# A change to a kernel

A Trainium2 kernel in Tile. Each change is traced through the code before it is run; then its result is given, and at the end why.

## The inputs

From the reference program:

~~~python
D_MODEL = 1024
BATCH = 1
SEQ = 512
DEPTH = 2
PLE_DIM = 256
ROPE_THETA = 10000.0
NORM_EPS = 1e-6
Q_BLOCK = 128
RET_WIDTH = D_MODEL // 2
RET_HEADS = 8
RET_HEAD_DIM = RET_WIDTH // RET_HEADS
RET_CHUNK = 128
S5_WIDTH = D_MODEL - RET_WIDTH
S5_GROUP = 16
S5_GROUPS = S5_WIDTH // S5_GROUP
S5_STATE = 64
EVEN_IN_WIDTH = 4 * RET_WIDTH + S5_WIDTH
MIX_WIDTH = RET_WIDTH + S5_WIDTH
DIFF_HEADS = 8
DIFF_QK_DIM = 64
DIFF_V_DIM = 2 * DIFF_QK_DIM
DIFF_QK_WIDTH = DIFF_HEADS * 2 * DIFF_QK_DIM
DIFF_WIDTH = DIFF_HEADS * DIFF_V_DIM
DIFF_IN_WIDTH = 2 * DIFF_QK_WIDTH + DIFF_WIDTH
FFN_HIDDEN = -(-8 * D_MODEL // (3 * 256)) * 256
N_EVEN = (DEPTH + 1) // 2
N_ODD = DEPTH // 2
kernel_name = "hybrid_retention_s5_diffattn_block"
_first_inputs = setup_inputs
_narrow_inputs = setup_inputs
~~~

The reference program's inputs, by name, type and shape:

~~~text
x: float32 [1, 512, 1024]
p: float32 [2, 1, 512, 256]
norm_mix: float32 [2, 1024]
norm_ffn: float32 [2, 1024]
norm_ple: float32 [2, 1024]
ret_s5_w_in: float32 [1, 1024, 2560]
ret_s5_w_out: float32 [1, 1024, 1024]
s5_lambda_re: float32 [1, 32, 64]
s5_lambda_im: float32 [1, 32, 64]
s5_b_re: float32 [1, 32, 64, 16]
s5_b_im: float32 [1, 32, 64, 16]
s5_c_re: float32 [1, 32, 16, 64]
s5_c_im: float32 [1, 32, 16, 64]
s5_d: float32 [1, 32, 16]
s5_log_step: float32 [1, 32]
s5_w_glu: float32 [1, 512, 512]
diff_w_qkv: float32 [1, 1024, 3072]
diff_w_o: float32 [1, 1024, 1024]
diff_lambda_q1: float32 [1, 64]
diff_lambda_k1: float32 [1, 64]
diff_lambda_q2: float32 [1, 64]
diff_lambda_k2: float32 [1, 64]
diff_subln: float32 [1, 128]
ffn_w_gate: float32 [2, 1024, 2816]
ffn_w_up: float32 [2, 1024, 2816]
ffn_w_down: float32 [2, 2816, 1024]
ple_w_proj: float32 [2, 256, 1024]
ple_w_gate: float32 [2, 1024, 1024]
final_norm: float32 [1024]
~~~

## The kernel

This version passes the check below.

~~~python
import math
from contextlib import ExitStack
import numpy as np
import concourse.bass as bass
from concourse import mybir
from concourse._compat import with_exitstack
F32 = mybir.dt.float32
F32R = mybir.dt.float32r
I32 = mybir.dt.int32
AF = mybir.ActivationFunctionType
ALU = mybir.AluOpType
AX = mybir.AxisListType.X
PSUM = bass.MemoryType.PSUM
DRAM = bass.MemoryType.DRAM
P = 128
D = 1024
S = 512
NT = S // P
KD = D // P
FH = 2816
NFT = FH // P
FA = 12
EPS = 1e-6
MAGIC = 12582912.0
TWO_PI = 2.0 * math.pi
INV_2PI = float(np.float32(1.0 / TWO_PI))
SIN_SCALE = 6.283185
LAMBDA_INIT = 0.8 - 0.6 * math.exp(-0.3)
NEG = -1.0e30
def _chop(x, bits):
    m, e = math.frexp(x)
    return math.ldexp(math.floor(m * 2 ** bits) / 2 ** bits, e)
C1 = _chop(TWO_PI, 11)
C2 = _chop(TWO_PI - C1, 11)
C3 = TWO_PI - C1 - C2
C23 = TWO_PI - C1
LOG2E = math.log2(math.e)
LN2A = _chop(math.log(2.0), 15)
LN2B = math.log(2.0) - LN2A
CONST0 = {}
_off = 0
for _n, _w in (("ident", 128), ("cos", 256), ("sin", 256), ("ones", 128)):
    CONST0[_n] = (_off, _w)
    _off += _w
CONST0_W = _off
CONST1 = {}
_off = 0
for _n, _w in (("gv", 32), ("go", 32), ("tri", 128), ("kvec", 17), ("offs", 34), ("nvec", 64),
               ("sgn", 1), ("eye16", 16), ("lre", 32), ("lim", 32), ("lst", 32), ("dsk", 32)):
    CONST1[_n] = (_off, _w)
    _off += _w
CONST1_W = _off
@with_exitstack
def trunk(ctx: ExitStack, tc, A, out, stop=None, tap=None):
    nc = tc.nc
    V, G, AC, PE, SP = nc.vector, nc.gpsimd, nc.scalar, nc.tensor, nc.sync
    cpool = ctx.enter_context(tc.tile_pool(name="cpool", bufs=1))
    wpool = ctx.enter_context(tc.tile_pool(name="wpool", bufs=5))
    rpool = ctx.enter_context(tc.tile_pool(name="rpool", bufs=3))
    hpool = ctx.enter_context(tc.tile_pool(name="hpool", bufs=1))
    spool = ctx.enter_context(tc.tile_pool(name="spool", bufs=3))
    psum = ctx.enter_context(tc.tile_pool(name="psum", bufs=1, space=PSUM))
    rings = {}
    def banks(**tags):
        rings.clear()
        n = 0
        for tag, w in tags.items():
            rings[tag] = [n, w, 0]
            n += w
    def f(t):
        return t.bitcast(F32)
    def bank(tag="mm"):
        r = rings[tag]
        n = f"b{(r[0] + r[2] % r[1]) // 2}"
        r[2] += 1
        return psum.tile([P, 512], F32, tag=n, name=n, bufs=2)
    def split(hi, lo, src, hi_eng=AC, lo_eng=V):
        if hi_eng is AC:
            AC.copy(out=hi, in_=src)
        else:
            hi_eng.tensor_copy(out=hi, in_=src)
        lo_eng.tensor_tensor(out=lo, in0=src, in1=f(hi), op=ALU.subtract)
    on_pool = [0]
    def wload(ap, lo_eng=V, parts=1):
        if on_pool[0] > 0:
            on_pool[0] -= 1
            lo_eng = G
        raw = rpool.tile([P, 1024], F32, tag="raw", name="raw")
        hi = wpool.tile([P, 1024], F32R, tag="whi", name="whi")
        lo = wpool.tile([P, 1024], F32R, tag="wlo", name="wlo")
        w = 1024 // parts
        for i in range(parts):
            cs = slice(i * w, (i + 1) * w)
            SP.dma_start(out=raw[:, cs], in_=ap[:, cs])
            split(hi[:, cs], lo[:, cs], raw[:, cs], lo_eng=lo_eng)
        return hi, lo
    def mm3(o, sh, sl, mh, ml, start, stop):
        PE.matmul(o, lhsT=sh, rhs=mh, start=start, stop=False)
        PE.matmul(o, lhsT=sh, rhs=ml, start=False, stop=False)
        PE.matmul(o, lhsT=sl, rhs=mh, start=False, stop=stop)
    def rsqrt_eps(dst, src, w):
        G.tensor_tensor(out=dst, in0=src, in1=mhalf[:, :w], op=ALU.pow)
    c0 = cpool.tile([P, CONST0_W], F32, name="c0")
    def k0(n):
        o, w = CONST0[n]
        return c0[:, o:o + w]
    ident = k0("ident")
    ones = k0("ones")
    cosT = k0("cos").rearrange("p (t d) -> p t d", t=NT)
    sinT = k0("sin").rearrange("p (t d) -> p t d", t=NT)
    mhalf = cpool.tile([P, 32], F32, name="mhalf")
    V.memset(mhalf, -0.5)
    hold = []
    ss = hpool.tile([P, 8, NT, 2], F32, name="ss")
    rst = hpool.tile([P, 8, NT], F32, name="rst")
    xh = hpool.tile([P, KD, S], F32R, name="xh")
    xl = hpool.tile([P, KD, S], F32R, name="xl")
    def sumsq(i, t, c):
        junk = spool.tile([P, 512], F32, tag="junk", name="junk", bufs=1)
        AC.activation(junk, hold[0][:, t, c * 512:(c + 1) * 512], AF.Square, scale=1.0 / 32.0,
                      accum_out=ss[:, i, t, c:c + 1])
    def rstd_of(i, t):
        m = spool.tile([P, 1], F32, tag="ms", name="ms")
        V.tensor_scalar(out=m, in0=ss[:, i, t, 0:1], scalar1=ss[:, i, t, 1:2], scalar2=EPS,
                        op0=ALU.add, op1=ALU.add)
        rsqrt_eps(rst[:, i, t:t + 1], m, 1)
    def open_norm(i):
        st = ExitStack()
        pool = st.enter_context(tc.tile_pool(name=f"norm{i}", bufs=1, side="left", reuse_waits="tile"))
        gain = pool.tile([P, D], F32, tag="gain", name="gain")
        SP.dma_start(out=gain, in_=A["gains"][i])
        def scaled(t):
            rstd_of(i, t)
            y = pool.tile([P, D], F32, tag="y", name="y", bufs=2)
            for c in range(2):
                cs = slice(c * 512, (c + 1) * 512)
                V.scalar_tensor_tensor(out=y[:, cs], in0=hold[0][:, t, cs], scalar=rst[:, i, t:t + 1], in1=gain[:, cs],
                                       op0=ALU.mult, op1=ALU.mult)
            return y
        def norm_t(t):
            y = scaled(t)
            for c in range(2):
                b = bank("tr")
                for j in range(4):
                    k = 4 * c + j
                    PE.transpose(out=b[:, j * P:(j + 1) * P], in_=y[:, k * P:(k + 1) * P], identity=ident)
                bv = b.rearrange("p (j n) -> p j n", j=4)
                split(xh[:, 4 * c:4 * c + 4, t * P:(t + 1) * P], xl[:, 4 * c:4 * c + 4, t * P:(t + 1) * P], bv)
        def out_t(t):
            y = scaled(t)
            SP.dma_start(out=out[t * P:(t + 1) * P, :], in_=y)
        norms.append(st)
        return norm_t if i < 5 else out_t
    norms = []
    def close_norm():
        norms.pop().close()
    def gemm_parts(xh, xl, pieces, kpp, evac, k0=0, lo_engs=(V,), last=(), ring="mm"):
        w = [wload(a, lo_engs[i % len(lo_engs)]) for i, a in enumerate(pieces)]
        wk = []
        for (hi, lo), n in zip(w, kpp):
            for j in range(n):
                wk.append((hi[:, j * 512:(j + 1) * 512], lo[:, j * 512:(j + 1) * 512]))
        n = len(wk)
        order = [k for k in range(n) if k not in last] + list(last)
        def part(t):
            b = bank(ring)
            for i, k in enumerate(order):
                mm3(b, xh[:, k0 + k, t * P:(t + 1) * P], xl[:, k0 + k, t * P:(t + 1) * P],
                    wk[k][0], wk[k][1], i == 0, i == n - 1)
            evac(t, b)
        def all_k():
            bs = [bank() for t in range(NT)]
            for k in range(n):
                for t in range(NT):
                    mm3(bs[t], xh[:, k0 + k, t * P:(t + 1) * P], xl[:, k0 + k, t * P:(t + 1) * P],
                        wk[k][0], wk[k][1], k == 0, k == n - 1)
            for t in range(NT):
                evac(t, bs[t])
        return part, all_k
    def gemm_nat(xh, xl, pieces, kpp, evac, t_outer=True, k0=0, lo_engs=(V,), last=(), ring="mm"):
        part, all_k = gemm_parts(xh, xl, pieces, kpp, evac, k0, lo_engs, last, ring)
        if t_outer:
            for t in range(NT):
                part(t)
        else:
            all_k()
    def rotary(dst, b, t, scalar, pool, bufs=2):
        t1 = pool.tile([P, 512], F32, tag="rt1", name="rt1", bufs=bufs)
        t2 = pool.tile([P, 512], F32, tag="rt2", name="rt2")
        bv = b.rearrange("p (g d) -> p g d", d=64)
        cb = cosT[:, t:t + 1, :].to_broadcast([P, 8, 64])
        s0 = sinT[:, t:t + 1, 0:32].to_broadcast([P, 8, 32])
        s1 = sinT[:, t:t + 1, 32:64].to_broadcast([P, 8, 32])
        t1v = t1.rearrange("p (g d) -> p g d", d=64)
        t2v = t2.rearrange("p (g d) -> p g d", d=64)
        V.scalar_tensor_tensor(out=t1v, in0=bv, scalar=scalar, in1=cb, op0=ALU.mult, op1=ALU.mult)
        V.scalar_tensor_tensor(out=t2v[:, :, 0:32], in0=bv[:, :, 32:64], scalar=scalar, in1=s0, op0=ALU.mult, op1=ALU.mult)
        V.scalar_tensor_tensor(out=t2v[:, :, 32:64], in0=bv[:, :, 0:32], scalar=scalar, in1=s1, op0=ALU.mult, op1=ALU.mult)
        G.tensor_tensor(out=dst, in0=t1, in1=t2, op=ALU.add)
    def residual_evac(i, c, do_sq=True, after=None):
        def ev(t, b):
            hs = hold[0][:, t, c * 512:(c + 1) * 512]
            V.tensor_tensor(out=hs, in0=b, in1=hs, op=ALU.add)
            if do_sq:
                sumsq(i, t, c)
            if after is not None:
                after(t)
        return ev
    def finish():
        ov = out.rearrange("(t p) d -> p t d", p=P)
        for t in range(NT):
            SP.dma_start(out=ov[:, t, :], in_=hold[0][:, t, :])
    dr = ctx.enter_context(tc.tile_pool(name="dr", bufs=1, space=DRAM))
    pjd = [dr.tile([NT, P, D], F32, name=f"pj{L}") for L in range(2)]
    def lazy(mk):
        parts = []
        def go(t):
            if not parts:
                parts.append(mk())
            parts[0](t)
        return [lambda t=t: go(t) for t in range(NT)]
    def ple_proj(L):
        def mk():
            ph, pl_ = wload(A["pT"][L])
            w = [wload(A["ple_proj"][L, c]) for c in range(2)]
            def part(t):
                pj = rpool.tile([P, 1024], F32, tag="raw", name="raw")
                for c in range(2):
                    b = bank()
                    for k in range(2):
                        ks = slice(k * 512 + t * P, k * 512 + (t + 1) * P)
                        ws = slice(k * 512, (k + 1) * 512)
                        mm3(b, ph[:, ks], pl_[:, ks], w[c][0][:, ws], w[c][1][:, ws], k == 0, k == 1)
                    AC.copy(out=pj[:, c * 512:(c + 1) * 512], in_=b)
                SP.dma_start(out=pjd[L][t], in_=pj)
            return part
        return lazy(mk)
    def mixer0():
        banks(mm=4, tr=2, sx=2)
        l0 = ExitStack()
        pl = l0.enter_context(tc.tile_pool(name="l0", bufs=1, side="right"))
        c1 = pl.tile([P, CONST1_W], F32, name="c1")
        def k1(n):
            o, w = CONST1[n]
            return c1[:, o:o + w]
        g0c = pl.tile([P, KD], F32, name="g0c")
        AC.copy(out=rst[:, 0, 0:1], in_=mhalf[:, 0:1])
        AC.dma_start(out=g0c, in_=A["g0c"])
        wu = []
        acc = pl.tile([P, 512], F32, tag="rt2", name="rt2")
        for pc in range(4):
            raw = rpool.tile([P, 1024], F32, tag="raw", name="raw")
            parts = 2 if pc == 0 else 1
            if parts == 1:
                SP.dma_start(out=raw, in_=A["xT"][pc])
            for j in range(2):
                k = 2 * pc + j
                rs = raw[:, j * 512:(j + 1) * 512]
                if parts == 2:
                    SP.dma_start(out=rs, in_=A["xT"][pc][:, j * 512:(j + 1) * 512])
                AC.activation(xh[:, k, :], rs, AF.Copy, scale=g0c[:, k:k + 1])
                V.scalar_tensor_tensor(out=xl[:, k, :], in0=rs, scalar=g0c[:, k:k + 1], in1=f(xh[:, k, :]),
                                       op0=ALU.mult, op1=ALU.subtract)
                if k == 0:
                    AC.activation(acc, rs, AF.Square, scale=1.0 / 32.0)
                else:
                    sq = pl.tile([P, 512], F32, tag="rt1", name="rt1", bufs=2)
                    AC.activation(sq, rs, AF.Square, scale=1.0 / 32.0)
                    G.tensor_tensor(out=acc, in0=acc, in1=sq, op=ALU.add)
            wu.append(wload(A["w_in"][4, pc], parts=parts))
            if pc == 0:
                SP.dma_start(out=c0, in_=A["const0"])
                SP.dma_start(out=c1, in_=A["const1"])
        sb0 = bank("sx")
        for t in range(NT):
            PE.matmul(sb0[:, t:t + 1], lhsT=acc[:, t * P:(t + 1) * P], rhs=ones[:, 0:1], start=True, stop=True)
        ms0 = spool.tile([P, NT], F32, tag="ms0", name="ms0", bufs=1)
        V.tensor_scalar(out=ms0, in0=sb0[:, 0:NT], scalar1=EPS, scalar2=None, op0=ALU.add)
        r0 = rst[:, 7, :]
        rsqrt_eps(r0, ms0, NT)
        rb = bank("sx")
        dg = pl.tile([P, NT, P], F32, tag="rt1", name="rt1", bufs=2)
        V.tensor_tensor(out=dg, in0=ident.unsqueeze(1).to_broadcast([P, NT, P]),
                        in1=r0.unsqueeze(2).to_broadcast([P, NT, P]), op=ALU.mult)
        PE.matmul(rb, lhsT=ones, rhs=dg.rearrange("p t x -> p (t x)"), start=True, stop=True)
        rbc = pl.tile([P, 512], F32, tag="rq", name="rq", bufs=2)
        AC.copy(out=rbc, in_=rb)
        ub = [bank() for _ in range(4)]
        for k in range(KD):
            whi, wlo = wu[k // 2]
            for ft in range(4):
                cs = slice((k % 2) * 512 + ft * P, (k % 2) * 512 + (ft + 1) * P)
                mm3(ub[ft], whi[:, cs], wlo[:, cs], xh[:, k, :], xl[:, k, :], k == 0, k == KD - 1)
        qT = pl.tile([P, 4, S], F32, name="qT")
        kT = pl.tile([P, 4, S], F32, name="kT")
        vh = pl.tile([P, NT, 512], F32R, name="vh")
        vl = pl.tile([P, NT, 512], F32R, name="vl")
        su = dr.tile([4, 8, 8, 16, 64], F32, name="su")
        sy = dr.tile([4, 8, 16, 8, 64], F32, name="sy")
        gs = pl.tile([P, NT, 512], F32, name="gs")
        def part0(c):
            return gemm_parts(xh, xl, [A["w_in"][c, i] for i in range(4)], [2] * 4,
                              lambda t, b: evs[c](t, b), lo_engs=(V, G))[0]
        parts = [part0(0)]
        s5 = ExitStack()
        sp = s5.enter_context(tc.tile_pool(name="s5", bufs=1, side="right"))
        for ft in range(4):
            uT = sp.tile([P, 8, 64], F32, tag=("Z", "X", "AT", "KK")[ft], name="uT")
            V.tensor_tensor(out=uT.rearrange("p j n -> p n j"), in0=ub[ft].rearrange("p (n j) -> p n j", j=8),
                            in1=rbc.rearrange("p (n j) -> p n j", j=8), op=ALU.mult)
            SP.dma_start(out=su[ft].rearrange("j g c n -> (g c) j n"), in_=uT)
        tsl = lambda n, w=32, bufs=1: sp.tile([P, w], F32, tag=n, name=n, bufs=bufs)
        lre, lim = k1("lre"), k1("lim")
        TT = lambda e, o, a, b, op: e.tensor_tensor(out=o, in0=a, in1=b, op=op)
        dl, a_, rd = tsl("dl"), tsl("a_"), tsl("rd")
        xs, xn, xr, xp = tsl("xs"), tsl("xn"), tsl("xr"), tsl("xp")
        xi = sp.tile([P, 32], I32, name="xi")
        def exp32(dst, src):
            V.tensor_scalar(out=xs, in0=src, scalar1=-87.0, scalar2=88.0, op0=ALU.max, op1=ALU.min)
            V.tensor_scalar(out=xn, in0=xs, scalar1=LOG2E, scalar2=None, op0=ALU.mult)
            V.tensor_scalar(out=xn, in0=xn, scalar1=MAGIC, scalar2=MAGIC, op0=ALU.add, op1=ALU.subtract)
            V.scalar_tensor_tensor(out=xr, in0=xn, scalar=-LN2A, in1=xs, op0=ALU.mult, op1=ALU.add)
            V.scalar_tensor_tensor(out=xr, in0=xn, scalar=-LN2B, in1=xr, op0=ALU.mult, op1=ALU.add)
            V.tensor_scalar(out=xp, in0=xr, scalar1=1.0 / math.factorial(8), scalar2=None, op0=ALU.mult)
            for i in range(7, 0, -1):
                V.scalar_tensor_tensor(out=xp, in0=xp, scalar=1.0 / math.factorial(i), in1=xr, op0=ALU.add, op1=ALU.mult)
            V.tensor_scalar(out=xp, in0=xp, scalar1=1.0, scalar2=None, op0=ALU.add)
            V.tensor_scalar(out=xi, in0=xn, scalar1=127.0, scalar2=8388608.0, op0=ALU.add, op1=ALU.mult)
            V.tensor_tensor(out=dst, in0=xp, in1=xi.bitcast(F32), op=ALU.mult)
        exp32(dl, k1("lst"))
        TT(V, a_, lim, dl, ALU.mult)
        TT(V, rd, lre, dl, ALU.mult)
        n1, r_ = tsl("n1"), tsl("r_")
        V.tensor_scalar(out=n1, in0=a_, scalar1=INV_2PI, scalar2=None, op0=ALU.mult)
        V.tensor_scalar(out=n1, in0=n1, scalar1=MAGIC, scalar2=MAGIC, op0=ALU.add, op1=ALU.subtract)
        V.scalar_tensor_tensor(out=r_, in0=n1, scalar=-C1, in1=a_, op0=ALU.mult, op1=ALU.add)
        V.scalar_tensor_tensor(out=r_, in0=n1, scalar=-C2, in1=r_, op0=ALU.mult, op1=ALU.add)
        V.scalar_tensor_tensor(out=r_, in0=n1, scalar=-C3, in1=r_, op0=ALU.mult, op1=ALU.add)
        bh = sp.tile([P, 32], F32R, name="bh")
        bl = tsl("bl")
        V.tensor_scalar(out=bh, in0=r_, scalar1=INV_2PI, scalar2=None, op0=ALU.mult)
        V.scalar_tensor_tensor(out=bl, in0=f(bh), scalar=-C1, in1=r_, op0=ALU.mult, op1=ALU.add)
        V.scalar_tensor_tensor(out=bl, in0=f(bh), scalar=-C23, in1=bl, op0=ALU.mult, op1=ALU.add)
        V.tensor_scalar(out=bl, in0=bl, scalar1=INV_2PI, scalar2=None, op0=ALU.mult)
        def frac(dst, tmp, eng=V):
            V.tensor_scalar(out=tmp, in0=dst, scalar1=MAGIC, scalar2=MAGIC, op0=ALU.add, op1=ALU.subtract)
            eng.tensor_tensor(out=dst, in0=dst, in1=tmp, op=ALU.subtract)
        kv = k1("kvec")
        mag = sp.tile([P, 17, 32], F32, tag="mag", name="mag")
        ph = sp.tile([P, 17, 32], F32, tag="tmp2", name="tmp2")
        tmpA = sp.tile([P, 1152], F32, tag="tmp", name="tmp")
        LM = sp.tile([P, 2, 17, 32], F32, tag="LM", name="LM")
        kvb = kv.unsqueeze(2).to_broadcast([P, 17, 32])
        def gb(x):
            return x.unsqueeze(1).to_broadcast([P, 17, 32])
        V.memset(mag[:, 0:1], 1.0)
        V.memset(mag[:, 16:17], 1.0)
        exp32(mag[:, 1], rd)
        for i in range(2, 9):
            TT(V, mag[:, i], mag[:, i // 2], mag[:, i - i // 2], ALU.mult)
        for i in range(1, 8):
            V.tensor_copy(out=mag[:, 16 - i], in_=mag[:, i])
        t17 = tmpA[:, 0:544].rearrange("p (k g) -> p k g", k=17)
        TT(G, ph, gb(f(bh)), kvb, ALU.mult)
        frac(ph, t17, G)
        TT(G, t17, gb(bl), kvb, ALU.mult)
        TT(G, ph, ph, t17, ALU.add)
        offs = k1("offs").rearrange("p (v k) -> p v k", v=2)
        for v in range(2):
            TT(G, LM[:, v], ph, offs[:, v].unsqueeze(2).to_broadcast([P, 17, 32]), ALU.add)
            frac(LM[:, v], t17, G)
        cs1 = sp.tile([P, 2, 32], F32, name="cs1")
        cst = sp.tile([P, 2, 32], F32, name="cst")
        V.tensor_copy(out=cs1[:, 1], in_=ph[:, 1])
        V.tensor_scalar(out=cs1[:, 0], in0=ph[:, 1], scalar1=0.25, scalar2=None, op0=ALU.add)
        frac(cs1, cst)
        AC.activation(LM, LM, AF.Sin, scale=SIN_SCALE)
        AC.activation(cs1, cs1, AF.Sin, scale=SIN_SCALE)
        for v in range(2):
            TT(G, LM[:, v], LM[:, v], mag, ALU.mult)
        TT(V, cs1, cs1, mag[:, 1:2, :].to_broadcast([P, 2, 32]), ALU.mult)
        num = tsl("num")
        V.tensor_scalar(out=num, in0=cs1[:, 0], scalar1=1.0, scalar2=None, op0=ALU.subtract)
        d1, d2, rden = tsl("d1"), tsl("d2"), tsl("rden")
        TT(V, d1, lre, lre, ALU.mult)
        TT(V, d2, lim, lim, ALU.mult)
        TT(V, d1, d1, d2, ALU.add)
        V.reciprocal(out=rden, in_=d1)
        cre, cim = tsl("cre"), tsl("cim")
        TT(V, cre, num, lre, ALU.mult)
        TT(V, d1, cs1[:, 1], lim, ALU.mult)
        TT(V, cre, cre, d1, ALU.add)
        TT(V, cre, cre, rden, ALU.mult)
        TT(V, cim, cs1[:, 1], lre, ALU.mult)
        TT(V, d2, num, lim, ALU.mult)
        TT(V, cim, cim, d2, ALU.subtract)
        TT(V, cim, cim, rden, ALU.mult)
        dI = sp.tile([P, 32, 16], F32, tag="dI", name="dI")[0:16]
        TT(V, dI, k1("dsk")[0:16].unsqueeze(2).to_broadcast([16, 32, 16]),
           k1("eye16")[0:16].unsqueeze(1).to_broadcast([16, 32, 16]), ALU.mult)
        Tms = [sp.tile([P, 8, P], F32, tag=f"Tm{i}", name=f"Tm{i}") for i in range(2)]
        for Tm in Tms:
            G.memset(Tm, 0.0)
        nvb = k1("nvec").unsqueeze(1).to_broadcast([P, 8, 64])
        sgn = k1("sgn")
        def s5_slice(ft):
            gsl = slice(8 * ft, 8 * ft + 8)
            Tm = Tms[ft % 2]
            U = sp.tile([P, 8, 64], F32, tag="U", name="U")
            for j in range(8):
                SP.dma_start(out=U[j * 16:(j + 1) * 16], in_=su[ft, j].rearrange("g c n -> c g n"))
            bc = sp.tile([P, 4, 128], F32, tag="bc", name="bc")
            SP.dma_start(out=bc, in_=A["s5bc"][ft])
            BA = sp.tile([P, 8, 16], F32, tag="BA", name="BA")
            BB = sp.tile([P, 8, 16], F32, tag="BB", name="BB")
            Bc = sp.tile([P, 8, 16], F32, tag="Bc", name="Bc")
            tb = sp.tile([P, 8, 16], F32, tag="tb", name="tb")
            bre, bim, cre_, cim_ = (bc[:, i].rearrange("p (g c) -> p g c", c=16) for i in range(4))
            crb = cre[:, gsl].unsqueeze(2).to_broadcast([P, 8, 16])
            cib = cim[:, gsl].unsqueeze(2).to_broadcast([P, 8, 16])
            TT(G, BA, bre, crb, ALU.mult)
            TT(G, tb, bim, cib, ALU.mult)
            TT(G, BA, BA, tb, ALU.subtract)
            TT(G, BB, bim, crb, ALU.mult)
            TT(G, tb, bre, cib, ALU.mult)
            TT(G, BB, BB, tb, ALU.add)
            G.tensor_copy(out=Bc[0:64], in_=BA[0:64])
            G.tensor_copy(out=Bc[64:128], in_=BB[64:128])
            Am = sp.tile([P, 8, P], F32, tag="Am", name="Am")
            tm = sp.tile([P, 1152], F32, tag="tmp", name="tmp")
            Av = Am.rearrange("p g (j c) -> p g j c", c=16)
            tv = tm[:, 0:1024].rearrange("p (g j c) -> p g j c", g=8, c=16)
            def cb(x, n):
                return x.unsqueeze(2).to_broadcast([P, 8, n, 16])
            def lb(v, a, n):
                return LM[:, v, a:a + n, gsl].rearrange("p k g -> p g k").unsqueeze(3).to_broadcast([P, 8, n, 16])
            TT(G, Av, cb(BA, 8), lb(0, 9, 8), ALU.mult)
            TT(G, tv, cb(BB, 8), lb(1, 9, 8), ALU.mult)
            TT(G, Am.rearrange("p g x -> p (g x)"), Am.rearrange("p g x -> p (g x)"), tm[:, 0:1024], ALU.add)
            AT = sp.tile([P, 8, P], F32, tag="AT", name="AT")
            for hf in range(2):
                b = bank("tr")
                for j in range(4):
                    PE.transpose(out=b[:, j * P:(j + 1) * P], in_=Am[:, 4 * hf + j], identity=ident)
                AC.copy(out=AT[:, 4 * hf:4 * hf + 4].rearrange("p g x -> p (g x)"), in_=b)
            W9 = sp.tile([P, 8, 144], F32, tag="W9", name="W9", bufs=2)
            tm2 = sp.tile([P, 1152], F32, tag="tmp2", name="tmp2")
            Wv = W9.rearrange("p g (k c) -> p g k c", c=16)
            t2v = tm2.rearrange("p (g k c) -> p g k c", g=8, c=16)
            TT(V, Wv, cb(cre_, 9), lb(0, 0, 9), ALU.mult)
            TT(V, t2v, cb(cim_, 9), lb(1, 0, 9), ALU.mult)
            TT(V, W9.rearrange("p g x -> p (g x)"), W9.rearrange("p g x -> p (g x)"), tm2, ALU.add)
            for hf in range(2):
                KK = sp.tile([P, 4, P], F32, tag="KK", name="KK")[0:16]
                b = bank("sx")
                for j in range(4):
                    g = 4 * hf + j
                    PE.matmul(b[0:16, j * P:(j + 1) * P], lhsT=Bc[:, g], rhs=W9[:, g, 0:128], start=True, stop=True)
                bv = b[0:16].rearrange("c (g x) -> c g x", g=4)
                V.tensor_tensor(out=KK[:, :, 0:16], in0=bv[:, :, 0:16],
                                in1=dI[:, 8 * ft + 4 * hf:8 * ft + 4 * hf + 4], op=ALU.add)
                AC.copy(out=KK[:, :, 16:128], in_=bv[:, :, 16:128])
                for j in range(8):
                    SP.dma_start(out=Tm[j * 16:(j + 1) * 16, 4 * hf:4 * hf + 4, j * 16:128], in_=KK[:, :, 0:128 - 16 * j])
            E = sp.tile([P, 2, 8, 64], F32, tag="E", name="E")
            te = sp.tile([P, 8, 64], F32, tag="T2", name="T2")
            bhb = f(bh)[:, gsl].unsqueeze(2).to_broadcast([P, 8, 64])
            blb = bl[:, gsl].unsqueeze(2).to_broadcast([P, 8, 64])
            TT(V, E[:, 1], bhb, nvb, ALU.mult)
            frac(E[:, 1], te)
            TT(V, te, blb, nvb, ALU.mult)
            TT(V, E[:, 1], E[:, 1], te, ALU.add)
            V.tensor_scalar(out=E[:, 0], in0=E[:, 1], scalar1=0.25, scalar2=None, op0=ALU.add)
            frac(E[:, 0], te)
            frac(E[:, 1], te)
            AC.activation(E[:, 0], E[:, 0], AF.Sin, scale=SIN_SCALE)
            AC.activation(E[:, 1], E[:, 1], AF.Sin, scale=sgn)
            vb = bank("sx")
            for g in range(8):
                PE.matmul(vb[:, g * 64:(g + 1) * 64], lhsT=AT[:, g], rhs=U[:, g], start=True, stop=True)
            T1 = sp.tile([P, 512], F32, tag="T1", name="T1")
            T2 = sp.tile([P, 512], F32, tag="T2", name="T2")
            Z = sp.tile([P, 512], F32, tag="Z", name="Z")
            Ec = E[:, 0].rearrange("p g n -> p (g n)")
            Es = E[:, 1].rearrange("p g n -> p (g n)")
            TT(V, T1, vb, Ec, ALU.mult)
            TT(V, T2[0:64], vb[64:128], Es[64:128], ALU.mult)
            TT(V, T2[64:128], vb[0:64], Es[0:64], ALU.mult)
            TT(V, T1, T1, T2, ALU.add)
            for g in range(8):
                ns = slice(g * 64, (g + 1) * 64)
                V.tensor_tensor_scan(out=Z[:, ns], data0=mag[:, 8, 8 * ft + g:8 * ft + g + 1].to_broadcast([P, 64]),
                                     data1=T1[:, ns], initial=0.0, op0=ALU.mult, op1=ALU.add)
            TT(V, T1, Z, Ec, ALU.mult)
            TT(V, T2[0:64], Z[64:128], Es[64:128], ALU.mult)
            TT(V, T2[64:128], Z[0:64], Es[0:64], ALU.mult)
            X = sp.tile([P, 8, 64], F32, tag="X", name="X")
            V.memset(X[:, :, 0:1], 0.0)
            T1v = T1.rearrange("p (g n) -> p g n", g=8)
            T2v = T2.rearrange("p (g n) -> p g n", g=8)
            TT(V, X[:, :, 1:64], T1v[:, :, 0:63], T2v[:, :, 0:63], ALU.subtract)
            yb = bank("sx")
            for g in range(8):
                o = yb[:, g * 64:(g + 1) * 64]
                PE.matmul(o, lhsT=Tm[:, g], rhs=U[:, g], start=True, stop=False)
                PE.matmul(o, lhsT=W9[:, g, 16:144], rhs=X[:, g], start=False, stop=True)
            Y = sp.tile([P, 8, 64], F32, tag="T1", name="T1")
            AC.activation(Y, yb.rearrange("p (g n) -> p g n", g=8), AF.Gelu_apprx_tanh)
            SP.dma_start(out=sy[ft].rearrange("i c g n -> (i c) g n"), in_=Y)
        def qk_evac(dst):
            def ev(t, b):
                q = pl.tile([P, 512], F32, tag="rq", name="rq", bufs=2)
                rotary(q, b, t, r0[:, t:t + 1], pl)
                tb = bank("tr")
                for j in range(4):
                    PE.transpose(out=tb[:, j * P:(j + 1) * P], in_=q[:, j * P:(j + 1) * P], identity=ident)
                AC.copy(out=dst[:, :, t * P:(t + 1) * P], in_=tb.rearrange("p (j n) -> p j n", j=4))
            return ev
        gv = k1("gv").rearrange("p (t e) -> p t e", t=NT)
        go = k1("go").rearrange("p (t e) -> p t e", t=NT)
        def v_evac(t, b):
            sc = spool.tile([P, 8], F32, tag="vs", name="vs")
            V.tensor_scalar(out=sc, in0=gv[:, t], scalar1=r0[:, t:t + 1], scalar2=None, op0=ALU.mult)
            vf = pl.tile([P, 512], F32, tag="rt1", name="rt1", bufs=2)
            V.tensor_tensor(out=vf.rearrange("p (e d) -> p e d", e=8), in0=b.rearrange("p (e d) -> p e d", e=8),
                            in1=sc.unsqueeze(2).to_broadcast([P, 8, 64]), op=ALU.mult)
            split(vh[:, t, :], vl[:, t, :], vf)
        def g_evac(t, b):
            AC.activation(gs[:, t, :], b, AF.Silu, scale=r0[:, t:t + 1])
        evs = [qk_evac(qT), qk_evac(kT), v_evac, g_evac]
        for c in range(4):
            s5_slice(c)
            for t in range(NT):
                parts[c](t)
            if c < 3:
                parts.append(part0(c + 1))
        rp = sp
        rt = s5
        mh, ml = xh, xl
        tri = k1("tri")
        gsv = gs.rearrange("p t (q x) -> p t q x", q=4)
        def ret_heads(hp):
            qkT = [x[:, i] for x in (rp.tile([P, 2, S], F32R, tag=n, name=n) for n in ("Am", "Tm0")) for i in range(2)]
            split(qkT[0], qkT[1], qT[:, hp])
            split(qkT[2], qkT[3], kT[:, hp])
            for e in range(2):
                hr = slice(e * 64, e * 64 + 64)
                sh = rp.tile([P, 1152], F32R, tag="W9", name="sh", bufs=2)
                sl = rp.tile([P, 1152], F32R, tag=("tmp", "tmp2")[e], name="sl")
                s3 = pl.tile([P, 2, P], F32R, tag="rq", name="rq", bufs=2)
                shl = [(sh[:, x:x + n], sl[:, x:x + n]) for x, n in ((0, 512), (512, 384), (896, 256))]
                shl.append((s3[:, 0], s3[:, 1]))
                bA, bB, bC = bank(), bank(), bank()
                dst = [bA[:, 0:512], bB[:, 0:384], bC[:, 0:256], bB[:, 384:512]]
                for kb in range(4):
                    ks = slice(kb * P, (kb + 1) * P)
                    qs = slice(kb * P, S)
                    mm3(dst[kb], qkT[2][hr, ks], qkT[3][hr, ks], qkT[0][hr, qs], qkT[1][hr, qs], True, True)
                    V.tensor_tensor(out=dst[kb][:, 0:P], in0=dst[kb][:, 0:P], in1=tri, op=ALU.mult)
                for kb in range(4):
                    split(*shl[kb], dst[kb])
                ob = bank("sx")
                vs = slice(hp * P, (hp + 1) * P)
                for kb in range(4):
                    mm3(ob[:, kb * P:], vh[:, kb, vs], vl[:, kb, vs], *shl[kb], kb == 0, kb == 3)
                AC.copy(out=qT[hr, hp, :], in_=ob[hr, :])
        def ret_norm(hp):
            b = bank("tr")
            for t in range(NT):
                PE.transpose(out=b[:, t * P:(t + 1) * P], in_=qT[:, hp, t * P:(t + 1) * P], identity=ident)
            bv = b.rearrange("p (e d) -> p e d", d=64)
            sm = lambda n: spool.tile([P, NT, 2], F32, tag=n, name=n, bufs=2)
            fl = lambda x: x.rearrange("p t e -> p (t e)")
            mu, vr, rr = sm("mu"), sm("vr"), sm("rr")
            goh = go[:, :, 2 * hp:2 * hp + 2]
            V.tensor_reduce(out=fl(mu), in_=bv, axis=AX, op=ALU.add)
            V.tensor_scalar(out=mu, in0=mu, scalar1=1.0 / 64, scalar2=None, op0=ALU.mult)
            xc = kT[:, hp, :]
            xv = xc.rearrange("p (e d) -> p e d", d=64)
            sq = pl.tile([P, 8, 64], F32, tag="rt1", name="rt1", bufs=2)
            V.tensor_tensor(out=xv, in0=bv, in1=fl(mu).unsqueeze(2).to_broadcast([P, 8, 64]), op=ALU.subtract)
            AC.activation(sq, xv, AF.Square, scale=0.125)
            V.tensor_reduce(out=fl(vr), in_=sq, axis=AX, op=ALU.add)
            V.tensor_tensor(out=vr, in0=vr, in1=goh, op=ALU.mult)
            V.tensor_tensor(out=vr, in0=vr, in1=goh, op=ALU.mult)
            V.tensor_scalar(out=vr, in0=vr, scalar1=EPS, scalar2=None, op0=ALU.add)
            rsqrt_eps(fl(rr), fl(vr), 8)
            V.tensor_tensor(out=rr, in0=rr, in1=goh, op=ALU.mult)
            V.tensor_tensor(out=xv, in0=xv, in1=fl(rr).unsqueeze(2).to_broadcast([P, 8, 64]), op=ALU.mult)
            G.tensor_tensor(out=xc.rearrange("p (t x) -> p t x", t=NT), in0=xc.rearrange("p (t x) -> p t x", t=NT),
                            in1=gsv[:, :, hp], op=ALU.mult)
            b2 = bank("tr")
            for t in range(NT):
                PE.transpose(out=b2[:, t * P:(t + 1) * P], in_=xc[:, t * P:(t + 1) * P], identity=ident)
            split(mh[:, hp], ml[:, hp], b2)
        def glu():
            yt = lambda tags, dt: [rp.tile([P, S], dt, tag=n, name="y") for n in tags]
            yg = yt(("T1", "Z", "X", "KK"), F32)
            yh = yt(("U", "bc", "T2", "mag"), F32R)
            yl = yt(("LM", "dI", "AT", "E"), F32R)
            for ft in range(4):
                for gg in range(8):
                    SP.dma_start(out=yg[ft][gg * 16:(gg + 1) * 16].rearrange("c (i n) -> c i n", i=8),
                                 in_=sy[ft, :, :, gg].rearrange("i c n -> c i n"))
                split(yh[ft], yl[ft], yg[ft])
            wg = [wload(A["w_glu"][i]) for i in range(2)]
            for ft in range(4):
                b = bank()
                for k in range(4):
                    cs = slice((k % 2) * 512 + ft * P, (k % 2) * 512 + (ft + 1) * P)
                    mm3(b, wg[k // 2][0][:, cs], wg[k // 2][1][:, cs], yh[k], yl[k], k == 0, k == 3)
                sg = pl.tile([P, 512], F32, tag="rt1", name="rt1", bufs=2)
                AC.activation(sg, b, AF.Sigmoid)
                G.tensor_tensor(out=sg, in0=sg, in1=yg[ft], op=ALU.mult)
                perm = lambda x: x.rearrange("p (n i) -> p i n", i=8)
                src = sg.rearrange("p (i n) -> p i n", i=8)
                AC.copy(out=perm(mh[:, 4 + ft]), in_=src)
                V.tensor_tensor(out=perm(ml[:, 4 + ft]), in0=src, in1=perm(f(mh[:, 4 + ft])), op=ALU.subtract)
        pf = ple_proj(0)
        for hp in range(4):
            ret_heads(hp)
            pf[hp]()
            if hp:
                ret_norm(hp - 1)
        glu()
        ret_norm(3)
        rt.close()
        hpool2 = ctx.enter_context(tc.tile_pool(name="hpool2", bufs=1, reuse_waits="tile"))
        h = hpool2.tile([P, NT, D], F32, name="h")
        hold[:] = [h]
        for t in range(NT):
            SP.dma_start(out=h[:, t, :], in_=A["xn"][t])
        nt = open_norm(0)
        for c in range(2):
            gemm_nat(mh, ml, [A["w_out"][c, i] for i in range(4)], [2] * 4, residual_evac(0, c, True, nt if c else None), last=() if c else (3,))
        l0.close()
    def mixer1():
        banks(mm=2, sc=2, tr=2, ob=2)
        st = ExitStack()
        ap = st.enter_context(tc.tile_pool(name="att", bufs=1, side="right"))
        msk = ap.tile([P, 512], F32, name="msk")
        SP.dma_start(out=msk, in_=A["amask"])
        sub = ap.tile([P, 1], F32, name="sub")
        SP.dma_start(out=sub, in_=A["subln"])
        lqk = ap.tile([P, 4, 64], F32, name="lqk")
        SP.dma_start(out=lqk, in_=A["lqk"])
        la = ap.tile([P, 2], F32, name="la")
        lam = ap.tile([P, 1], F32, name="lam")
        lt = ap.tile([P, 64], F32, name="lt")
        for i in range(2):
            V.tensor_tensor(out=lt, in0=lqk[:, 2 * i], in1=lqk[:, 2 * i + 1], op=ALU.mult)
            V.tensor_reduce(out=la[:, i:i + 1], in_=lt, axis=AX, op=ALU.add)
        AC.activation(la, la, AF.Exp)
        V.tensor_scalar(out=lam, in0=la[:, 1:2], scalar1=la[:, 0:1], scalar2=LAMBDA_INIT, op0=ALU.subtract, op1=ALU.subtract)
        on_pool[0] = 5
        qkT = ap.tile([P, 4, 4, S], F32, name="qkT")
        vn = ap.tile([P, NT, D], F32, name="vn")
        rp = st.enter_context(tc.tile_pool(name="arot", bufs=1, side="right"))
        close_norm()
        def proj(c):
            def ev(t, b):
                if c < 4:
                    q = rp.tile([P, 512], F32, tag="rq", name="rq", bufs=2)
                    rotary(q, b, t, 1.0, rp, 1)
                    tb = bank("tr")
                    for j in range(4):
                        PE.transpose(out=tb[:, j * P:(j + 1) * P], in_=q[:, j * P:(j + 1) * P], identity=ident)
                    AC.copy(out=qkT[:, c, :, t * P:(t + 1) * P], in_=tb.rearrange("p (j n) -> p j n", j=4))
                else:
                    AC.copy(out=vn[:, t, (c % 2) * 512:(c % 2) * 512 + 512], in_=b)
            return gemm_parts(xh, xl, [A["w_qkv"][c, i] for i in range(4)], [2] * 4, ev)[0]
        hst = ExitStack()
        hp_ = hst.enter_context(tc.tile_pool(name="heads", bufs=1, side="right", reuse_waits="tile"))
        def head(hd):
            hs = slice(hd * P, (hd + 1) * P)
            qk = []
            for src in (qkT[:, hd // 2, hd % 2], qkT[:, hd // 2, 2 + hd % 2]):
                hi = hp_.tile([P, S], F32R, tag="qkh", name="qkh", bufs=3)
                lo = hp_.tile([P, S], F32R, tag="qkl", name="qkl", bufs=3)
                split(hi, lo, src, lo_eng=G)
                qk.append((hi, lo))
            vv = hp_.tile([P, NT, 2, P], F32R, tag="vv", name="vv", bufs=2)
            split(vv[:, :, 0], vv[:, :, 1], vn[:, :, hs], lo_eng=G)
            on = vn[:, :, hs]
            obs = {}
            z = spool.tile([P, NT, 2], F32, tag="z", name="z", bufs=2)
            rz = spool.tile([P, NT, 2], F32, tag="rz", name="rz", bufs=2)
            mx = spool.tile([P, NT, 2], F32, tag="mx", name="mx", bufs=2)
            cc = spool.tile([P, NT], F32, tag="cc", name="cc", bufs=2)
            def unit(qb):
                n = (qb + 1) * P
                qs = slice(qb * P, n)
                Pm = hp_.tile([P, 2, n], F32, tag=f"Pm{qb}", name="Pm")
                for m in range(2):
                    ms = slice(m * 64, m * 64 + 64)
                    if m == 0 or qb > 1:
                        sb_ = bank("sc")
                    so = sb_[:, 0:n] if qb > 1 else sb_[:, m * n:(m + 1) * n]
                    mm3(so, qk[0][0][ms, qs], qk[0][1][ms, qs], qk[1][0][ms, 0:n], qk[1][1][ms, 0:n], True, True)
                    V.tensor_tensor_reduce(out=Pm[:, m], in0=so, in1=msk[:, 512 - n:512], scale=-0.125,
                                           scalar=3.0e38, op0=ALU.add, op1=ALU.min, accum_out=mx[:, qb, m:m + 1])
                for m in range(2):
                    AC.activation(Pm[:, m], Pm[:, m], AF.Exp, bias=mx[:, qb, m:m + 1], scale=-1.0,
                                  accum_out=z[:, qb, m:m + 1])
                V.reciprocal(out=rz[:, qb], in_=z[:, qb])
                V.tensor_scalar(out=cc[:, qb:qb + 1], in0=rz[:, qb, 1:2], scalar1=z[:, qb, 0:1], scalar2=lam,
                                op0=ALU.mult, op1=ALU.mult)
                V.scalar_tensor_tensor(out=Pm[:, 0], in0=Pm[:, 1], scalar=cc[:, qb:qb + 1], in1=Pm[:, 0],
                                       op0=ALU.mult, op1=ALU.add)
                tb = bank("tr")
                for kb in range(qb + 1):
                    PE.transpose(out=tb[:, kb * P:(kb + 1) * P], in_=Pm[:, 0, kb * P:(kb + 1) * P], identity=ident)
                wh = hp_.tile([P, n], F32R, tag=f"wh{qb}", name="wh")
                wl = hp_.tile([P, n], F32R, tag=f"wl{qb}", name="wl")
                split(wh, wl, tb[:, 0:n])
                if qb % 2:
                    obs[qb // 2] = bank("ob").rearrange("p (q i d) -> p q i d", q=2, i=2)
                ob = obs[qb // 2]
                for kb in range(qb + 1):
                    ks = slice(kb * P, (kb + 1) * P)
                    PE.matmul(ob[:, qb % 2], lhsT=wh[:, ks], rhs=vv[:, kb], start=kb == 0, stop=False)
                    PE.matmul(ob[:, qb % 2, 0], lhsT=wl[:, ks], rhs=vv[:, kb, 0], start=False, stop=kb == qb)
                if qb % 2 == 0:
                    AC.copy(out=on[:, qb:qb + 2], in_=ob[:, :, 1])
                    V.tensor_tensor(out=on[:, qb:qb + 2], in0=ob[:, :, 0], in1=on[:, qb:qb + 2], op=ALU.add)
            def tail():
                sq = spool.tile([P, 512], F32, tag="junk", name="junk", bufs=1)[:, 0:P]
                q2 = spool.tile([P, NT], F32, tag="q2", name="q2")
                rr = spool.tile([P, NT], F32, tag="rr4", name="rr4")
                for qb in range(NT):
                    AC.activation(sq, on[:, qb], AF.Square, scale=1.0 / math.sqrt(128.0),
                                  accum_out=q2[:, qb:qb + 1])
                V.tensor_tensor(out=q2, in0=q2, in1=rz[:, :, 0], op=ALU.mult)
                V.tensor_tensor(out=q2, in0=q2, in1=rz[:, :, 0], op=ALU.mult)
                V.tensor_scalar(out=q2, in0=q2, scalar1=EPS, scalar2=None, op0=ALU.add)
                rsqrt_eps(rr, q2, NT)
                V.scalar_tensor_tensor(out=rr, in0=rr, scalar=1.0 - LAMBDA_INIT, in1=rz[:, :, 0],
                                       op0=ALU.mult, op1=ALU.mult)
                V.tensor_tensor(out=on, in0=on,
                                in1=rr.unsqueeze(2).to_broadcast([P, NT, P]), op=ALU.mult)
                b2 = bank("tr")
                for qb in range(NT):
                    PE.transpose(out=b2[:, qb * P:(qb + 1) * P], in_=on[:, qb], identity=ident)
                if hd < 4:
                    AC.activation(qkT[:, hd // 2, hd % 2], b2, AF.Copy, scale=sub)
                else:
                    AC.activation(xh[:, hd], b2, AF.Copy, scale=sub)
                    V.scalar_tensor_tensor(out=xl[:, hd], in0=b2, scalar=sub, in1=f(xh[:, hd]),
                                           op0=ALU.mult, op1=ALU.subtract)
            return unit, tail
        def o_split():
            for hd in range(4):
                split(xh[:, hd], xl[:, hd], qkT[:, hd // 2, hd % 2], lo_eng=G)
        def wo(c, half, *ev):
            return gemm_parts(xh, xl, [A["w_o"][c, i] for i in (2 * half, 2 * half + 1)], [2] * 2,
                              residual_evac(3, c, *ev), k0=4 * half)[0]
        fill = {}
        def put(a, b, fs):
            for i, fn in enumerate(fs):
                fill.setdefault(a + i * (b - a) // len(fs), []).append(fn)
        put(0, 6, lazy(lambda: proj(1)))
        put(6, 14, lazy(lambda: proj(2)) + lazy(lambda: proj(5)))
        put(14, 21, lazy(lambda: proj(3)))
        put(21, 22, [o_split])
        put(25, 32, ple_proj(1))
        put(26, 38, lazy(lambda: wo(0, 0, False)) + lazy(lambda: wo(1, 0, False)))
        for c in (0, 4):
            part = proj(c)
            for t in range(NT):
                part(t)
        tail = None
        for u in range(32):
            with tc.high_priority(offset=60):
                if u % 4 == 0:
                    prev, (unit, tail) = tail, head(u // 4)
                unit(3 - u % 4)
                if u % 4 == 1 and prev is not None:
                    prev()
            for fn in fill.get(u, []):
                fn()
        tail()
        banks(mm=4, tr=2, ob=2)
        for u in range(32, 40):
            for fn in fill.get(u, []):
                fn()
        hst.close()
        nt = open_norm(3)
        for c in range(2):
            part = wo(c, 1, True, nt if c else None)
            for t in range(NT):
                part(t)
        st.close()
    def ffn(L, i_in, i_out):
        banks(mm=6, tr=2)
        st = ExitStack()
        fp = st.enter_context(tc.tile_pool(name=f"ffn{L}", bufs=1, side="right"))
        close_norm()
        ah = al = None
        on_pool[0] = 6
        def gu(ft):
            return bank(), bank(), [wload(A["gateup"][L, ft, i]) for i in range(2)]
        def gu_mm(w, a, b):
            for o, (whi, wlo) in zip(w[:2], w[2]):
                for k in range(KD):
                    cs = slice(k * P, (k + 1) * P)
                    mm3(o[:, a:b], whi[:, cs], wlo[:, cs], xh[:, k, a:b], xl[:, k, a:b], k == 0, k == KD - 1)
        first = [gu(0), gu(1)]
        for w in first:
            gu_mm(w, 0, 256)
        for ft in range(NFT):
            if ft in (0, FA):
                ah = fp.tile([P, FA, S], F32R, tag="ah", name="ah")
                al = fp.tile([P, FA, S], F32R, tag="al", name="al")
            if ft < 2:
                w = first[ft]
                gu_mm(w, 256, 512)
            else:
                w = gu(ft)
                gu_mm(w, 0, 512)
            gb, ub = w[:2]
            sg = fp.tile([P, 512], F32, tag="sg", name="sg", bufs=2)
            pr = fp.tile([P, 512], F32, tag="pr", name="pr", bufs=2)
            AC.activation(sg, gb, AF.Silu)
            V.tensor_tensor(out=pr, in0=ub, in1=sg, op=ALU.mult)
            fi = ft % FA
            split(ah[:, fi], al[:, fi], pr)
            if ft in (FA - 1, NFT - 1):
                half = 0 if ft == FA - 1 else 1
                prs = range(6) if half == 0 else range(6, 11)
                nt = open_norm(i_out) if half else None
                for c in range(2):
                    gemm_nat(ah, al, [A["down"][L, c, i] for i in prs], [2] * len(prs),
                             residual_evac(i_out, c, half == 1, nt if c else None), t_outer=(half == 1 and c == 1))
        st.close()
    def ple(L, i_in, i_out):
        st = ExitStack()
        pp = st.enter_context(tc.tile_pool(name=f"ple{L}", bufs=1, side="right"))
        on_pool[0] = 5
        pj = pp.tile([P, NT, D], F32, name="pj")
        for t in range(NT):
            SP.dma_start(out=pj[:, t, :], in_=pjd[L][t])
        close_norm()
        nt = open_norm(i_out)
        for c in range(2):
            def ev(t, b, c=c):
                cs = slice(c * 512, (c + 1) * 512)
                sg = pp.tile([P, 512], F32, tag="sg", name="sg", bufs=3)
                AC.activation(sg, b, AF.Sigmoid)
                V.tensor_tensor(out=sg, in0=sg, in1=pj[:, t, cs], op=ALU.mult)
                V.tensor_tensor(out=hold[0][:, t, cs], in0=hold[0][:, t, cs], in1=sg, op=ALU.add)
                sumsq(i_out, t, c)
                if c:
                    nt(t)
            gemm_nat(xh, xl, [A["ple_gate"][L, c, i] for i in range(4)], [2] * 4, ev)
        st.close()
    for name, fn in (("mix0", mixer0), ("ffn0", lambda: ffn(0, 0, 1)), ("ple0", lambda: ple(0, 1, 2)),
                     ("mix1", mixer1), ("ffn1", lambda: ffn(1, 3, 4)), ("ple1", lambda: ple(1, 4, 5))):
        fn()
        if stop == name:
            finish()
            break
    close_norm()
def _chunks(w, n):
    k, c = w.shape
    r = w.reshape(k // P // 2, 2, P, c // n, n)
    return r.transpose(3, 0, 2, 1, 4).reshape(c // n, k // P // 2, P, 2 * n)
def _ft(w):
    return w.reshape(KD, P, NFT, P).transpose(2, 1, 0, 3).reshape(NFT, P, KD * P)
def _constants():
    f32 = np.float32
    d = 64
    inv = (f32(10000.0) ** (-np.arange(0, d, 2, dtype=f32) / f32(d))).astype(f32)
    ang = (np.arange(S, dtype=f32)[:, None] * inv[None, :]).astype(f32).astype(np.float64)
    cos = np.concatenate([np.cos(ang), np.cos(ang)], 1)
    sin = np.concatenate([-np.sin(ang), np.sin(ang)], 1)
    tok = lambda a: a.reshape(NT, P, -1).transpose(1, 0, 2).reshape(P, -1)
    c0 = np.zeros((P, CONST0_W), f32)
    c1 = np.zeros((P, CONST1_W), f32)
    def put(c, tab, n, a):
        o, w = tab[n]
        c[:, o:o + w] = a
    put(c0, CONST0, "ident", np.eye(P))
    put(c0, CONST0, "cos", tok(cos))
    put(c0, CONST0, "sin", tok(sin))
    put(c0, CONST0, "ones", 1.0)
    gamma = 1.0 - 2.0 ** (-5.0 - np.arange(8))
    e = np.arange(S)[:, None] - 256.0
    put(c1, CONST1, "gv", tok(gamma[None, :] ** (-e)))
    put(c1, CONST1, "go", tok(0.125 * gamma[None, :] ** e))
    put(c1, CONST1, "tri", np.triu(np.ones((P, P))))
    put(c1, CONST1, "kvec", np.concatenate([np.arange(9), np.arange(7, -1, -1)]))
    offs = np.zeros((2, 2, 17))
    offs[0, 0, :9], offs[1, 0, :9] = 0.25, 0.5
    offs[0, 1, :9], offs[1, 1, :9] = 0.5, 0.75
    offs[0, 0, 9:], offs[1, 0, 9:] = 0.25, 0.0
    offs[0, 1, 9:], offs[1, 1, 9:] = 0.5, 0.25
    put(c1, CONST1, "offs", np.repeat(offs.reshape(2, 34), 64, 0))
    put(c1, CONST1, "nvec", 8.0 * np.arange(64))
    put(c1, CONST1, "sgn", np.repeat([[-SIN_SCALE], [SIN_SCALE]], 64, 0))
    put(c1, CONST1, "eye16", np.vstack([np.eye(16)] * 8))
    q, k = np.arange(P)[:, None], np.arange(P)[None, :]
    amask = np.zeros((P, 512), f32)
    amask[:, 384:] = np.where(k <= q, 0.0, NEG)
    return c0, c1, amask
def prepare(inp):
    f32 = np.float32
    g = {k: np.asarray(v, dtype=f32) for k, v in inp.items()}
    c0, c1, amask = _constants()
    def put(n, a):
        o, w = CONST1[n]
        c1[:, o:o + w] = a
    dup = lambda a: np.concatenate([a, a], 0)
    put("lre", dup(g["s5_lambda_re"][0].T))
    put("lim", dup(g["s5_lambda_im"][0].T))
    put("lst", np.broadcast_to(g["s5_log_step"][0], (P, 32)))
    put("dsk", np.tile(g["s5_d"][0].T, (8, 1)))
    x = g["x"][0]
    A = {"const0": c0, "const1": c1, "amask": amask}
    A["g0c"] = g["norm_mix"][0].reshape(KD, P).T
    A["xT"] = _chunks(x.T, S)[0]
    A["xn"] = x.reshape(NT, P, D)
    A["pT"] = np.stack([_chunks(g["p"][i, 0].T, S)[0, 0] for i in range(2)])
    rows = [g["norm_ffn"][0], g["norm_ple"][0], g["norm_mix"][1], g["norm_ffn"][1], g["norm_ple"][1], g["final_norm"]]
    A["gains"] = np.stack([np.broadcast_to(r, (P, D)) for r in rows])
    A["w_in"] = _chunks(g["ret_s5_w_in"][0], 512)
    bt = lambda a: dup(a.transpose(1, 0, 2)).reshape(P, 4, 128).transpose(1, 0, 2)
    ct = lambda a: dup(a.transpose(2, 0, 1)).reshape(P, 4, 128).transpose(1, 0, 2)
    A["s5bc"] = np.stack([bt(g["s5_b_re"][0]), bt(g["s5_b_im"][0]), ct(g["s5_c_re"][0]), ct(g["s5_c_im"][0])], 2)
    A["w_glu"] = _chunks(g["s5_w_glu"][0], 512)[0]
    A["w_out"] = _chunks(g["ret_s5_w_out"][0], 512)
    wq = g["diff_w_qkv"][0]
    cols = [wq[:, o + 256 * i:o + 256 * (i + 1)] for i in range(4) for o in (0, D)] + [wq[:, 2 * D:]]
    A["w_qkv"] = _chunks(np.concatenate(cols, 1), 512)
    A["w_o"] = _chunks(g["diff_w_o"][0], 512)
    A["subln"] = g["diff_subln"][0].reshape(P, 1)
    lqk = np.stack([g["diff_lambda_q1"][0], g["diff_lambda_k1"][0], g["diff_lambda_q2"][0], g["diff_lambda_k2"][0]])
    A["lqk"] = np.broadcast_to(lqk, (P, 4, 64))
    A["gateup"] = np.stack([np.stack([_ft(g["ffn_w_gate"][i]), _ft(g["ffn_w_up"][i])], 1) for i in range(2)])
    A["down"] = np.stack([_chunks(g["ffn_w_down"][i], 512) for i in range(2)])
    A["ple_gate"] = np.stack([_chunks(g["ple_w_gate"][i], 512) for i in range(2)])
    A["ple_proj"] = np.stack([_chunks(g["ple_w_proj"][i], 512)[:, 0] for i in range(2)])
    return {k: np.ascontiguousarray(v, dtype=f32) for k, v in A.items()}
def kernel(**inputs):
    import concourse.bacc as bacc
    import concourse.tile as tile
    from concourse.bass_utils import run_bass_kernel_spmd
    A = prepare(inputs)
    nc = bacc.Bacc("TRN2", target_bir_lowering=False, num_devices=1)
    aps = {n: nc.dram_tensor(f"in_{n}_dram", a.shape, F32, kind="ExternalInput").ap() for n, a in A.items()}
    out = nc.dram_tensor("out_0_dram", (S, D), F32, kind="ExternalOutput").ap()
    with tile.TileContext(nc, schedule_with_timeline_sim=True) as tc:
        trunk(tc, aps, out)
    r = run_bass_kernel_spmd(nc, [{f"in_{n}_dram": a for n, a in A.items()}], core_ids=[0])
    return np.asarray(r.results[0]["out_0_dram"]).reshape(1, S, D)
~~~

## The check

Each version is built for the chip and then run in the instruction-level simulator with its race detector on. The run must end, and the outputs must be finite and agree with the reference within bounds. A version can fail by a data race, a semaphore race, a deadlock, NaN or inf, wrong values, a read of memory that it has not written, or a refusal by the build. The simulator fills memory that was never written with NaN and refuses most reads of bytes that still belong to an earlier tile. Tile gives a tile its slot at its first write; tiles of one tag take their slots in the order in which the code first writes them, while other ready work may be reordered; a deadlock over slots is found when the kernel is built.

## Change 1, to the kernel above

~~~diff
--- before.py
+++ after.py
@@ -530,9 +530,9 @@
         evs = [qk_evac(qT), qk_evac(kT), v_evac, g_evac]
         for c in range(4):
             s5_slice(c)
-            for t in range(NT):
-                parts[c](t)
             if c < 3:
+                for t in range(NT):
+                    parts[c](t)
                 parts.append(part0(c + 1))
         rp = sp
         rt = s5
@@ -616,10 +616,9 @@
                 src = sg.rearrange("p (i n) -> p i n", i=8)
                 AC.copy(out=perm(mh[:, 4 + ft]), in_=src)
                 V.tensor_tensor(out=perm(ml[:, 4 + ft]), in0=src, in1=perm(f(mh[:, 4 + ft])), op=ALU.subtract)
-        pf = ple_proj(0)
         for hp in range(4):
             ret_heads(hp)
-            pf[hp]()
+            parts[3](hp)
             if hp:
                 ret_norm(hp - 1)
         glu()
~~~

### Trace

1. The diff, hunk by hunk.
 - Hunk 1: in the `for c in range(4)` loop, the four `parts[c](t)` calls move under `if c < 3`. The c = 3 GEMM (gate columns, evacuated by `g_evac` into `gs`) is no longer issued there. Touched: `gs`, `xh`/`xl`, the "mm" ring, the "whi"/"wlo" slots.
 - Hunk 2: `pf = ple_proj(0)` is removed and `parts[3](hp)` is added after `ret_heads(hp)`. The header counts 10 old and 9 new lines, while only 9 old lines are printed. The missing one fits `pf[hp]()`, which stood between `ret_heads(hp)` and `if hp:` and is absent from the new side. Touched: `pjd[0]`, `gs`, `xh`/`xl`, banks.

2. Weights. Does holding w_in[3] longer exhaust `wpool` (5 slots per tag)? At c = 2 `parts.append(part0(3))` takes four slots. `ret_heads` and `ret_norm` call no `wload`; the next one is in `glu()`, after `parts[3](3)`, the last reader. With `ple_proj(0)` gone there are no further loads in the loop. No slot cycle; this closes.

3. Banks. `banks(mm=4, tr=2, sx=2)` maps "mm" to b0 and b1 with two buffers each. Per hp, `ret_heads` takes three banks for each of two e values, and then the part takes one. `g_evac` reads that bank through ScalarE and releases it. The bank's evacuation does not wait on a later tile of the same ring. Each part is one accumulation group, opened with `i == 0`, in its own bank. Closed.

4. Who writes `gs` before its first read? The writer is `AC.activation(gs[:, t, :], b, AF.Silu, scale=r0[:, t:t + 1])`, one token block t per call and all 512 columns. The reader, in `ret_norm(hp)`, is `in1=gsv[:, :, hp]`, with `gsv = gs.rearrange("p t (q x) -> p t q x", q=4)`: all four token blocks, 128 columns.
 - hp = 0: `parts[3](0)` writes gs[:, 0]; no `ret_norm`.
 - hp = 1: `parts[3](1)` writes gs[:, 1]; `ret_norm(0)` then reads gs[:, 0..3, 0:128]. Blocks 2 and 3 have no earlier writer.
 - hp = 2: `parts[3](2)` writes gs[:, 2]; `ret_norm(1)` reads block 3, still unwritten.
 - hp = 3: block 3 is written, and `ret_norm(2)` and `ret_norm(3)` see all four blocks.
 
 Could the scheduler move the late writes ahead of the early read? Tile derives dependencies from the traced order, so the write of gs[:, 2] comes after the read in `ret_norm(0)` as a write-after-read. No schedule repairs it. Half of what `ret_norm(0)` reads (2 of 4 blocks) was never written: a finding.

5. Does `parts[3]` still read the normalised input? `mh, ml = xh, xl`, and `ret_norm(0)` ends with `split(mh[:, hp], ml[:, hp], b2)`, replacing xh[:, 0] and xl[:, 0] for all 512 tokens. `parts[3](2)` comes afterwards and multiplies `xh[:, k0 + k, t * P:(t + 1) * P]` for k = 0..7, so its k = 0 operand is retention output. `parts[3](3)` then has k = 0 and k = 1 replaced. This is ordered, hence no race, but the values are wrong on every schedule. It would be a second fault even with `gs` complete.

6. Who writes `pjd[0]` now? Its only writer is `SP.dma_start(out=pjd[L][t], in_=pj)` inside `ple_proj(L)`. The remaining call is `put(25, 32, ple_proj(1))`, which is L = 1. The reader stands: `ple(0, 1, 2)` runs `SP.dma_start(out=pj[:, t, :], in_=pjd[L][t])` with L = 0 for t = 0..3. A DRAM tile is read with no write anywhere in the program. Second finding of the same kind, independent of ordering. The build may already object; its wording cannot be read from the printed lines.

7. Operands of the moved code: `g_evac` is a ScalarE read of fp32 PSUM with a [P, 1] scale from `rst[:, 7, :]`, written before the projections. Nothing later in `mixer0` writes index 7. Legal.

8. Weighing. Both certain unwritten reads, `gs` blocks 2 and 3 in `ret_norm(0)` and all of `pjd[0]` in `ple(0)`, precede any output comparison. The overwritten `xh` of step 5 would give wrong values, but is met only after the first `gs` read. Never-written memory holds NaN. The forecast is a failure on a read of memory that was never written; a report as NaN is the nearest alternative.

Verdict before the run: it reads memory that it has not written, or goes out of bounds (chance of passing: 1 in 100).

### Result

The version read memory that it had not written, or went out of bounds.

~~~text
RuntimeError: Attempt to read data for sbuf tensor gs_288 (id: 45) accessed memory that's partially uninitialized
~~~

## Why change 1 failed

Another version passed the same check. Against the failing version:

~~~diff
--- before.py
+++ after.py
@@ -616,13 +616,21 @@
                 src = sg.rearrange("p (i n) -> p i n", i=8)
                 AC.copy(out=perm(mh[:, 4 + ft]), in_=src)
                 V.tensor_tensor(out=perm(ml[:, 4 + ft]), in0=src, in1=perm(f(mh[:, 4 + ft])), op=ALU.subtract)
-        for hp in range(4):
-            ret_heads(hp)
-            parts[3](hp)
-            if hp:
-                ret_norm(hp - 1)
+        ret_heads(0)
+        parts[3](0)
+        parts[3](1)
+        ret_heads(1)
+        parts[3](2)
+        parts[3](3)
+        ret_norm(0)
+        ret_heads(2)
+        ret_norm(1)
         glu()
+        ret_heads(3)
+        ret_norm(2)
         ret_norm(3)
+        for fn in ple_proj(0):
+            fn()
         rt.close()
         hpool2 = ctx.enter_context(tc.tile_pool(name="hpool2", bufs=1, reuse_waits="tile"))
         h = hpool2.tile([P, NT, D], F32, name="h")
~~~

`ret_norm(hp)` multiplies by `gsv[:, :, hp]`, which spans all four token blocks of `gs` for 128 columns. The only writer is `g_evac`, one token block `gs[:, t, :]` per call of `parts[3](t)`. In the failing loop, `ret_norm(0)` follows only `parts[3](0)` and `parts[3](1)`, so two of the four blocks it reads are unwritten. The message names `gs` and "partially uninitialized". It does not name the reader; `ret_norm(0)` is likely, as the first read in traced order. Tile derives dependencies from that order, so the later writes wait behind the read.

The rule comes from the code and the message: every block must be written before the first full-width read.

The repair issues all four `parts[3]` calls before `ret_norm(0)`. This is a cure: the gate values really exist by then, and `parts[3](3)` also precedes `split(mh[:, hp], ml[:, hp], b2)`, which overwrites `xh`, since `mh, ml = xh, xl`. The original kernel was protected because all of `parts[3]` ran before the first `ret_heads`.

The added `ple_proj(0)` calls restore the only writer of `pjd[0]`.

The result on a chip would be wrong too (not run): by the code, the gate would multiply by bytes `g_evac` had not yet produced, and two later gate blocks would come from overwritten input.

The trace in hindsight. The forecast was right. Step 4 decided it: blocks 2 and 3 of `gs` are missing at `ret_norm(0)`, and block 3 at `ret_norm(1)`; the recount agrees. Step 1 is false on one point: the hunk prints all 10 old lines, the removed `pf[hp]()` among them, so no line is missing and nothing had to be inferred. Its conclusion that the call was removed is right. Step 6 left open whether the build might object to the never-written `pjd[0]`. The message is a refused read of `gs`, so no such objection came first; how that read would have been reported stays not run. The second faults, steps 5 and 6, are both gone from the passing version: every `parts[3]` call precedes `ret_norm(0)`, and `ple_proj(0)` runs again.

To carry over. When a producer that writes one token block per call is interleaved with a consumer indexed by another axis, list which blocks each consumer call reads and check that all were written. Check also whether the consumer's output aliases the producer's remaining input, and whether a removed call was some buffer's only writer.
